# A change to a kernel

A Trainium2 kernel in raw Bass. Each change is traced through the code before it is run; then its result is given, and at the end why.

## The inputs

From the reference program:

~~~python
D_MODEL = 1024
BATCH = 1
SEQ = 256
DEPTH = 1
HEAD_DIM = 64
A_HEADS = 8
B_HEADS = 8
N_SELF_HEADS = A_HEADS + B_HEADS
W_A = A_HEADS * HEAD_DIM
W_B = B_HEADS * HEAD_DIM
MOBA_BLOCK = 256
MOBA_TOPK = 3
MOBA_Q_CHUNK = 64
Q_BLOCK = 128
DSA_KV_RANK = 256
IDX_HEADS = 8
IDX_DIM = 32
DSA_TOPK = 256
REL_BUCKETS = 32
REL_MAX_DIST = 128
X_HEADS = 4
W_X = X_HEADS * HEAD_DIM
MEM_LEN = 256
N_GROUPS = 4
EXPERTS_PER_GROUP = 8
N_EXPERTS = N_GROUPS * EXPERTS_PER_GROUP
EXPERT_TOPK = 2
D_EXPERT = 512
MOE_BLOCK = 256
EPS = 1e-6
NEG = -1e30
OFF_AQ = 0
OFF_AK = OFF_AQ + W_A
OFF_AV = OFF_AK + W_A
OFF_BQ = OFF_AV + W_A
OFF_CKV = OFF_BQ + W_B
OFF_IQ = OFF_CKV + DSA_KV_RANK
OFF_IK = OFF_IQ + IDX_HEADS * IDX_DIM
OFF_IW = OFF_IK + IDX_DIM
OFF_GA = OFF_IW + IDX_HEADS
OFF_GB = OFF_GA + D_MODEL
IN_COLS = OFF_GB + D_MODEL
kernel_name = 'hybrid_moba_dsa_hmoe_block'
_drawn_inputs = setup_inputs
def setup_inputs(seed: int = 0) -> dict:
    key = jax.random.key(seed)
    ks = jax.random.split(key, 26)
    def nrm(k, shape, scale):
        return jax.random.normal(k, shape, jnp.float32) * scale
    def gain(k, shape):
        return 1.0 + 0.02 * jax.random.normal(k, shape, jnp.float32)
    L = DEPTH
    return {
        'x': nrm(ks[0], (BATCH, SEQ, D_MODEL), 1.0),
        'mem': nrm(ks[1], (BATCH, MEM_LEN, D_MODEL), 1.0),
        'rel_bias': nrm(ks[2], (REL_BUCKETS, N_SELF_HEADS), 0.5),
        'final_norm': gain(ks[3], (D_MODEL,)),
        'norm_mix': gain(ks[4], (L, D_MODEL)),
        'w_in': nrm(ks[5], (L, D_MODEL, IN_COLS), D_MODEL ** -0.5),
        'ckv_norm': gain(ks[6], (L, DSA_KV_RANK)),
        'w_uk': nrm(ks[7], (L, DSA_KV_RANK, W_B), DSA_KV_RANK ** -0.5),
        'w_uv': nrm(ks[8], (L, DSA_KV_RANK, W_B), DSA_KV_RANK ** -0.5),
        'w_oa': nrm(ks[9], (L, W_A, D_MODEL), W_A ** -0.5),
        'w_ob': nrm(ks[10], (L, W_B, D_MODEL), W_B ** -0.5),
        'w_out': nrm(ks[11], (L, D_MODEL, D_MODEL), D_MODEL ** -0.5),
        'norm_x': gain(ks[12], (L, D_MODEL)),
        'mem_norm': gain(ks[13], (L, D_MODEL)),
        'wq_x': nrm(ks[14], (L, D_MODEL, W_X), D_MODEL ** -0.5),
        'wk_x': nrm(ks[15], (L, D_MODEL, W_X), D_MODEL ** -0.5),
        'wv_x': nrm(ks[16], (L, D_MODEL, W_X), D_MODEL ** -0.5),
        'wo_x': nrm(ks[17], (L, W_X, D_MODEL), W_X ** -0.5),
        'norm_moe': gain(ks[18], (L, D_MODEL)),
        'w_group': nrm(ks[19], (L, D_MODEL, N_GROUPS), D_MODEL ** -0.5),
        'b_group': nrm(ks[20], (L, N_GROUPS), 0.01),
        'w_router': nrm(ks[21], (L, D_MODEL, N_EXPERTS), D_MODEL ** -0.5),
        'b_router': nrm(ks[22], (L, N_EXPERTS), 0.01),
        'w1': nrm(ks[23], (L, N_EXPERTS, D_MODEL, D_EXPERT), D_MODEL ** -0.5),
        'w3': nrm(ks[24], (L, N_EXPERTS, D_MODEL, D_EXPERT), D_MODEL ** -0.5),
        'w2': nrm(ks[25], (L, N_EXPERTS, D_EXPERT, D_MODEL), D_EXPERT ** -0.5),
    }
def setup_inputs(seed=0):
    import zlib
    import numpy as np
    out = dict(_drawn_inputs(seed))
    spreads = {}
    factors = {'final_norm': 9.034,
     'ckv_norm': 4.828,
     'norm_x': 4.887,
     'mem_norm': 4.769,
     'b_group': 33.496,
     'b_router': 43.473,
     'norm_moe': 8.0}
    for name, (base, spread) in spreads.items():
        noise = np.random.default_rng([zlib.crc32(name.encode()), seed]).standard_normal(out[name].shape)
        drawn = base * np.exp(spread * noise) if base else spread * noise
        out[name] = jnp.asarray(drawn.astype(out[name].dtype))
    for name, factor in factors.items():
        out[name] = (out[name] * factor).astype(out[name].dtype)
    return out
~~~

## The kernel

This version passes the check below. Parts that the changes do not touch are left out, as marked.

~~~python
import math
from contextlib import ExitStack
import numpy as np
import concourse.bass as bass
from concourse import mybir
ALU = mybir.AluOpType
ACT = mybir.ActivationFunctionType
AX_X = mybir.AxisListType.X
F32 = mybir.dt.float32
F32R = mybir.dt.float32r
I32 = mybir.dt.int32
P = 128
T, D = 256, 1024
TT = T // P
KD = D // P
HEADS, HD = 8, 64
W_HEADS = HEADS * HD
RANK = 256
IDX_HEADS, IDX_DIM = 8, 32
TOPK = min(256, T // 4)
BUCKETS, MAX_DIST = 32, 128
MEM, X_HEADS = 256, 4
W_X = X_HEADS * HD
GROUPS, PER_GROUP = 4, 8
EXPERTS = GROUPS * PER_GROUP
D_E = 512
FC = D_E // P
N_RT = GROUPS + EXPERTS
EPS = 1e-6
NEG = -1e30
TAKEN = -3e38
SCALE = HD ** -0.5
C_AQ, C_AK, C_AV, C_BQ = (i * W_HEADS for i in range(4))
C_CKV = 4 * W_HEADS
C_IQ = C_CKV + RANK
C_IK = C_IQ + IDX_HEADS * IDX_DIM
C_GA = C_IK + IDX_DIM + IDX_HEADS
C_GB = C_GA + D
SLOTS = 32
SHARE = P // SLOTS
STEPS = EXPERTS // SHARE
ROUNDS = T // SLOTS
RING = 3
MOE_SLOTS = [9, 6, 7, 1, 2, 3, 4, 5, 8, 0, 10]
MOE_RING = len(MOE_SLOTS)
AGAIN_RING = 8
SLOT = 4096
SLICE = SLOT // SHARE
MOE_CHUNKS = 12
UNROLL = 2
TURNS = STEPS // UNROLL
TURN_CHUNKS = UNROLL * MOE_CHUNKS
ALL_UNITS = STEPS * MOE_CHUNKS
K_ID, K_LT, K_ONE, K_CAUSAL = 0, P, 2 * P, 3 * P
K_SLOT = K_CAUSAL + 3 * P
K_N = K_SLOT + SLOTS
# ... lines 57 to 77 left out
JOBS = (["iq", "ikw", "ckv", "ckvT", "aq0", "aq1", "ak0", "ak1", "av0", "av1", "km", "vm"]
# ... lines 79 to 82 left out
CHUNKS = ["ckv_iq", "aq", "ak", "av", "kx_vx", "ga0", "ga1", "uk_uv", "bq", "gb0", "gb1",
          "oa", "ob", "out0", "out1", "qx_ox"]
LAST_JOB = {"ckv_iq": "ckv", "aq": "aq1", "ak": "ak1", "av": "av1", "kx_vx": "vm", "ga0": "ga1", "ga1": "ga3",
            "uk_uv": "vb1", "bq": "bq1", "gb0": "gb1", "gb1": "gb3", "oa": "oa3", "ob": "ob3", "out0": "out1",
            "out1": "out3", "qx_ox": "xo3"}
PARTS = {"uk_uv": 2, "kx_vx": 2, "qx_ox": 2}
assert (len(CHUNKS) - 1) % RING == MOE_SLOTS[-2]
SPLITS = (["iq", "ikw", "ckv", "aq0", "aq1", "ak0", "ak1", "av0", "av1", "km", "vm"] + [f"ga{i}" for i in range(4)]
          + ["bq0", "bq1", "gb0", "gb1", "gb2", "oa0", "gb3", "oa1", "oa2", "oa3"]
          + [f"ob{i}" for i in range(4)] + [f"out{i}" for i in range(4)] + ["qx"])
SLOT_JOBS = [[], ["km", "vm"], ["ga0", "ga1"], ["ga2", "ga3"], ["bq0", "bq1"], ["gb0", "gb1"], ["gb2", "oa0"],
             ["gb3", "oa1"], ["oa2", "oa3"]]
POOL_LOW = ()
IKW = 4 * IDX_DIM + IDX_HEADS
def low_parts(name):
    by_pool = name in POOL_LOW
    return by_pool, sum((n in POOL_LOW) == by_pool for n in SPLITS[:SPLITS.index(name) + 1])
def landed(name):
    c = CHUNKS.index(name)
    return c % RING, 16 * sum(PARTS.get(CHUNKS[i], 1) for i in range(c % RING, c + 1, RING))
def front_parts(s):
    return sum(PARTS.get(CHUNKS[i], 1) for i in range(s, len(CHUNKS), RING)) if s < RING else 0
def unit_landed(q):
    s = MOE_SLOTS[q % MOE_RING]
    return s, 16 * (front_parts(s) + q // MOE_RING + 1)
def again_landed(j):
    i = j % AGAIN_RING
    s = MOE_SLOTS[i]
    first_time = len(range(i, ALL_UNITS, MOE_RING))
    return s, 16 * (front_parts(s) + first_time + j // AGAIN_RING + 1)
def decoder_layer(nc, x, mem, rel_bias, final_norm, norm_mix, w_in, ckv_norm, w_uk, w_uv, w_oa, w_ob,
                  w_out, norm_x, mem_norm, wq_x, wk_x, wv_x, wo_x, norm_moe, w_group, b_group,
                  w_router, b_router, w1, w3, w2, consts, buckets, below, out):
    with ExitStack() as ctx:
        def sb(name, shape, dt=F32):
            return ctx.enter_context(nc.sbuf_tensor(name, shape, dt))
        def sem(name):
            return ctx.enter_context(nc.semaphore(name))
        slots_own = sb("slots_own", [P, RING, SLOT])
        with ExitStack() as early:
            def sb_early(name, shape):
                return early.enter_context(nc.sbuf_tensor(name, shape, F32R))
# ... lines 125 to 131 left out
        x_sb = sb("x_sb", [P, TT, D])
        xn = sb("xn", [P, TT, D])
        with ExitStack() as early:
            h_high, h_low = (early.enter_context(nc.sbuf_tensor(f"h_{p}", [P, KD, T], F32R)) for p in ("high", "low"))
# ... lines 136 to 152 left out
        memory_kv_data = sb("memory_kv_data", [P, D])
# ... lines 154 to 161 left out
        gain = sb("gain", [P, 5, KD])
# ... lines 163 to 168 left out
        rstd = sb("rstd", [P, 6, 2])
# ... lines 170 to 176 left out
        rs = sb("rs", [P, 4, TT])
        rl = sb("rl", [P, TT, GROUPS + EXPERTS])
        wanted = sb("wanted", [P, TT, 2, 8])
        most = sb("most", [P, 1])
        most_i = sb("most_i", [P, 1], I32)
        mem_sb = ga[:].rearrange("p a b -> p (a b)").rearrange("p (t d) -> p t d", t=TT)
        junk = gb
        relu = xn
        relu4 = relu[:].rearrange("p a b -> p (a b)")[:, 0:4 * 3 * P].rearrange("p (h c) -> p h c", h=4)
        bias_rows = probT[0:2 * HEADS, 0, 0, :]
        one_hot = probT[0:BUCKETS, 1, 0, :]
        below_sb = probT[0:2 * HEADS, 1, 1, :]
        iwT = memory_kv_data[0:IDX_HEADS, 0:T]
        ckvT = iqT
        qxT = iqT
        unpicked = score
        oxT = ckvn
        def flat(buf):
            return buf.rearrange("p a b -> p (a b)")
        xprob = flat(ga[:]).rearrange("p (h t m) -> p h t m", h=X_HEADS, t=TT)
        xprobT = flat(gb[:]).rearrange("p (h m t) -> p h m t", h=X_HEADS, m=2)
        rt = flat(gb[:])[:, 0:14 * TT * EXPERTS].rearrange(
            "p (n t e) -> p n t e", n=14, t=TT)
        fgain = memory_kv_data[:]
        xT = ga
# ... lines 202 to 206 left out
        actT = flat(vb[:])[:, 0:D_E].rearrange("p (f s) -> p f s", f=FC)
        selwT = flat(vb[:])[:, D_E:D_E + T]
        sel = iqT[:, 0].rearrange("p (t e s) -> p t e s", t=TT, e=SHARE)
        selw = iqT[:, 1].rearrange("p (t e s) -> p t e s", t=TT, e=SHARE)
        ident = const[:, K_ID:K_ID + P]
        ps = ctx.enter_context(nc.psum_tensor("ps", [P, 8, 512], F32))
        turned = ps[:, 2:6, :].rearrange("p b (k t) -> p (b k) t", k=2)
        bias_dram = nc.dram_tensor("bias_rows_dram", [2 * HEADS, T + P], F32).ap()
        bias_rep = nc.dram_tensor("bias_rep_dram", [2 * HEADS, P, T + P], F32).ap()
        mem_in, ident_in, const_in, gain_in = sem("mem_in"), sem("ident_in"), sem("const_in"), sem("gain_in")
        iq_in = sem("iq_in")
        x_in = [sem(f"x_in{t}") for t in range(TT)]
        gain0_in = sem("gain0_in")
        small_in, tab_in, bias_out, bias_repeated, bias_in, fgain_in = (
            sem("small_in"), sem("tab_in"), sem("bias_out"), sem("bias_repeated"), sem("bias_in"), sem("fgain_in"))
        slot_in = [sem(f"slot_in{i}") for i in range(MOE_RING)]
        chunk_used = sem("chunk_used")
        half_set = sem("half_set")
        squares = [sem(f"squares{t}") for t in range(TT)]
        rstd_set = [sem(f"rstd_set{t}") for t in range(TT)]
        xn_set = [sem(f"xn_set{t}") for t in range(TT)]
        mem_scaled = [sem(f"mem_scaled{t}") for t in range(TT)]
        turn_done = sem("turn_done")
        h_high_set, h_low_set = sem("h_high_set"), sem("h_low_set")
        split_high = sem("split_high")
        low_set = (sem("low_set_v"), sem("low_set_p"))
        o_split, merge_added, merge_high = sem("o_split"), sem("merge_added"), sem("merge_high")
        biasrow_done, biasrow_set = sem("biasrow_done"), sem("biasrow_set")
# ... lines 235 to 270 left out
        def job(name):
            j = JOBS.index(name)
            return j % 2, j // 2 + 1
        def job_computed(eng, name):
            b, n = job(name)
            eng.wait_ge(proj_done[b], n)
            return ps[:, b, :]
        def job_evacuated(eng, name):
            b, n = job(name)
            eng.wait_ge(proj_free[b], n)
        def evacuates(ins, name):
            ins.then_inc(proj_free[job(name)[0]], 1)
        def chunk(name):
            return ring[CHUNKS.index(name) % RING]
        def w512(name):
            return chunk(name).rearrange("p (k n) -> p k n", k=KD)
        def halves(name):
            return chunk(name).rearrange("p (a k n) -> p a k n", a=2, k=KD)
        def weights(name):
            if name in ("iq", "ckv"):
                return "ckv_iq", halves("ckv_iq")[:, ("iq", "ckv").index(name)]
            if name in ("km", "vm"):
                return "kx_vx", halves("kx_vx")[:, ("km", "vm").index(name)]
            if name == "qx":
                return "qx_ox", halves("qx_ox")[:, 0]
            stem, i = name[:-1], int(name[-1])
            if stem in ("oa", "ob"):
                return stem, chunk(stem).rearrange("p (k n) -> p k n", k=4)[:, :, 256 * i:256 * i + 256]
            c = f"{stem}{i // 2}" if stem in ("ga", "gb", "out") else stem
            return c, w512(c)[:, :, 256 * (i % 2):256 * (i % 2) + 256]
        def part(buf, name):
            k, n = (KD, IKW) if name == "ikw" else weights(name)[1].shape[1:]
            return buf[:, SPLITS.index(name) % 2, 0:k * n].rearrange("p (k n) -> p k n", k=k)
        def pieces(name, buf):
            dst = part(buf, name)
            if name != "ikw":
                return [(weights(name)[1], dst)]
            keys = w_ikw[:, :, 0:IDX_DIM].unsqueeze(2).to_broadcast([P, KD, 4, IDX_DIM])
            return [(keys, dst[:, :, 0:4 * IDX_DIM].rearrange("p k (j d) -> p k j d", j=4)),
                    (w_ikw[:, :, IDX_DIM:], dst[:, :, 4 * IDX_DIM:])]
        def chunk_landed(eng, name):
            s, v = landed(name)
            eng.wait_ge(slot_in[s], v)
        def weights_landed(eng, name):
            if name == "ikw":
                eng.wait_ge(ikw_in, 16)
            elif name == "iq":
                eng.wait_ge(iq_in, 16)
            else:
                chunk_landed(eng, weights(name)[0])
        def weights_split(eng, name):
            by_pool, n = low_parts(name)
            eng.wait_ge(low_set[by_pool], n)
        def low_weights(eng, name):
            eng.wait_ge(split_high, SPLITS.index(name) + 1)
            for (src, low), (_, high) in zip(pieces(name, w_low), pieces(name, w_high)):
                m = eng.tensor_tensor(low, src, high.bitcast(F32), ALU.subtract)
            m.then_inc(low_set[low_parts(name)[0]], 1)
        w_in2, w_out2 = w_in[0], w_out[0]
        block = ctx.enter_context(nc.Block())
        @block.sync
        def _(sp):
            def cols(c0, n):
                return w_in2.rearrange("(p k) n -> p k n", k=KD)[:, :, c0:c0 + n]
            def chunk_done(name):
                if name in SPLITS:
                    weights_split(sp, SPLITS[SPLITS.index(name) - 1])
                    weights_split(sp, name)
                else:
                    job_computed(sp, name)
            def fill(name, parts):
                c = CHUNKS.index(name)
                if c >= RING:
                    chunk_done(LAST_JOB[CHUNKS[c - RING]])
                at = 0
                for src in parts:
                    n = src.shape[1] * src.shape[2]
                    dst = chunk(name)[:, at:at + n].rearrange("p (k n) -> p k n", n=src.shape[2])
                    sp.dma_start(dst, src).then_inc(slot_in[c % RING], 16)
                    at += n
            x_v = x[0].rearrange("(t p) d -> p t d", p=P)
            sp.dma_start(x_sb[:, 0, :], x_v[:, 0, :]).then_inc(x_in[0], 16)
            sp.dma_start(x_sb[:, 1, :], x_v[:, 1, :]).then_inc(x_in[1], 16)
            sp.dma_start(ident, consts[:, 0:P]).then_inc(ident_in, 16)
            sp.dma_start(gain[:, 0, :], norm_mix[0].rearrange("(p k) -> p k", k=KD)).then_inc(gain0_in, 16)
            sp.dma_start(halves("ckv_iq")[:, 0], cols(C_IQ, 256)).then_inc(iq_in, 16)
            sp.dma_start(w_ikw, cols(C_IK, IDX_DIM + IDX_HEADS)).then_inc(ikw_in, 16)
            sp.dma_start(rel_sb[:], rel_bias).then_inc(tab_in, 16)
            sp.dma_start(one_hot, buckets).then_inc(tab_in, 16)
            sp.dma_start(below_sb, below).then_inc(tab_in, 16)
            sp.dma_start(halves("ckv_iq")[:, 1], cols(C_CKV, 256)).then_inc(slot_in[0], 16)
            sp.dma_start(mem_sb, mem[0].rearrange("(t p) d -> p t d", p=P)).then_inc(mem_in, 16)
            sp.dma_start(const[:, P:], consts[:, P:]).then_inc(const_in, 16)
            sp.dma_start(gain_c[:], ckv_norm[0].rearrange("(p k) -> p k", k=2)).then_inc(gain_in, 16)
            with nc.allow_non_contiguous_dma(reason="gains of 1024 numbers, once"):
                sp.dma_start(gain[:, 1, :], mem_norm[0].rearrange("(k p) -> p k", p=P)).then_inc(gain_in, 16)
            fill("aq", [cols(C_AQ, 512)])
            fill("ak", [cols(C_AK, 512)])
            with nc.allow_non_contiguous_dma(reason="gains of 1024 numbers, once"):
                sp.dma_start(gain[:, 2, :], norm_x[0].rearrange("(k p) -> p k", p=P)).then_inc(small_in, 16)
                sp.dma_start(gain[:, 4, :], norm_moe[0].rearrange("(k p) -> p k", p=P)).then_inc(small_in, 16)
                sp.dma_start(w_rt[:, :, 0:GROUPS], w_group[0].rearrange("(k p) n -> p k n", k=KD)).then_inc(small_in, 16)
            sp.dma_start(w_rt[:, :, GROUPS:], w_router[0].rearrange("(k p) n -> p k n", k=KD)).then_inc(small_in, 16)
            sp.dma_start(gain[:, 3, :], norm_moe[0].rearrange("(p k) -> p k", k=KD)).then_inc(small_in, 16)
            sp.dma_start(b_rt[:, 0:GROUPS], b_group.to_broadcast([P, GROUPS])).then_inc(small_in, 16)
            sp.dma_start(b_rt[:, GROUPS:], b_router.to_broadcast([P, EXPERTS])).then_inc(small_in, 16)
# ... lines 377 to 400 left out
            def load_unit(matrix, expert, s, signal):
                src = expert_weights[matrix][:, bass.ds(expert, 1), :]
                sp.dma_start(ring[s].unsqueeze(1), src).then_inc(signal, 16)
            def load_slice(matrix, expert, i, n, s, signal):
                src = expert_weights[matrix][:, expert:expert + SHARE, i * n:(i + 1) * n]
                sp.dma_start(ring[s].rearrange("p (e n) -> p e n", e=SHARE), src).then_inc(signal, 16)
            def load(q):
                step, j = q // MOE_CHUNKS, q % MOE_CHUNKS
                s = MOE_SLOTS[q % MOE_RING]
                if step == 0 and j < 8:
                    load_slice(j % 2, 0, j // 2, SLICE, s, slot_in[s])
                elif step == STEPS - 1 and j >= 8:
                    load_slice(2, step * SHARE, j - 8, SLICE, s, slot_in[s])
                else:
                    load_unit(j // SHARE, step * SHARE + j % SHARE, s, slot_in[s])
# ... lines 416 to 434 left out
            def load_again(turn, expert):
                for j in range(TURN_CHUNKS):
                    sp.wait_ge(chunk_used, sp.snap(turn * TURN_CHUNKS + (ALL_UNITS + j - AGAIN_RING + 1)))
                    sp.sem_inc(chunk_asked, 1)
                    e = sp.snap(expert + (j // MOE_CHUNKS * SHARE + j % SHARE))
                    s, _ = again_landed(j)
                    load_unit(j % MOE_CHUNKS // SHARE, e, s, slot_in[s])
# ... lines 442 to 449 left out
            for t in range(TT):
                sp.wait_ge(out_set[t], 1)
                sp.dma_start(out_v[:, t, :], xn[:, t, :]).then_inc(out_written, 16)
            sp.wait_ge(out_written, 16 * TT)
        @block.tensor
        def _(pe):
            def turn(src, ready):
                for t in range(TT):
                    pe.wait_ge(ready[t], 1)
                    for b in range(4):
                        for k in range(2 * b, 2 * b + 2):
                            m = pe.transpose(turned[:, k, t * P:(t + 1) * P], src[:, t, k * P:(k + 1) * P], ident)
                        if t == TT - 1:
                            m.then_inc(turn_done, 1)
            def turn_residual(b):
                pe.wait_ge(resid_set, b + 1)
                for k in range(2 * b, 2 * b + 2):
                    for t in range(TT):
                        m = pe.transpose(turned[:, k, t * P:(t + 1) * P], x_sb[:, t, k * P:(k + 1) * P], ident)
                m.then_inc(turn_done, 1)
            h = (h_high, h_low)
            def h_ready(n):
                def ready(k):
                    if k % 2 == 0:
                        pe.wait_ge(h_low_set, 4 * n + k // 2 + 1)
                return ready
            def begin(name):
                b, n = job(name)
                if n > 1:
                    pe.wait_ge(proj_free[b], n - 1)
                return ps[:, b, :]
            def end(ins, name):
                ins.then_inc(proj_done[job(name)[0]], 1)
            def columns(name, w, src, blocks, width):
                o = begin(name)
                kk = w.shape[1]
                for i, c in enumerate(blocks):
                    for k in range(kk):
                        m = pe.matmul(o[:, i * width:(i + 1) * width], w[:, k, c * P:(c + 1) * P], src[:, k, :],
                                      start=(k == 0), stop=(k == kk - 1))
                end(m, name)
                return m
            def rows(name, w, src, tiles, c0, n):
                o = begin(name)
                kk = w.shape[1]
                for i, t in enumerate(tiles):
                    for k in range(kk):
                        m = pe.matmul(o[:, i * n:(i + 1) * n], src[:, k, t * P:(t + 1) * P], w[:, k, c0:c0 + n],
                                      start=(k == 0), stop=(k == kk - 1))
                end(m, name)
                return m
            def split_columns(name, src, ready=None):
                o = begin(name)
                weights_split(pe, name)
# ... lines 504 to 513 left out
                end(m, name)
            def split_rows(name, src, ready=None):
                o = begin(name)
                weights_split(pe, name)
                wh, wl = part(w_high, name), part(w_low, name)
                for t in range(TT):
                    for k in range(KD):
                        if ready and t == 0:
                            ready(k)
                        for j, (w, x_) in enumerate(((wh, src[0]), (wl, src[0]), (wh, src[1]))):
                            m = pe.matmul(o[:, t * 256:(t + 1) * 256], x_[:, k, t * P:(t + 1) * P], w[:, k, :],
                                          start=(k + j == 0), stop=(k == KD - 1 and j == 2))
                end(m, name)
            pe.wait_ge(ident_in, 16)
            turn(xn, xn_set)
            pe.wait_ge(tab_in, 48)
            m = pe.matmul(ps[0:2 * HEADS, 7, 0:3 * P], rel_sb[:], one_hot, start=True, stop=True)
            m.then_inc(biasrow_done, 1)
            o = begin("iq")
            wh, wl = part(w_high, "iq"), part(w_low, "iq")
            for j, (w, x_) in enumerate(((wh, h_high), (wl, h_high), (wh, h_low))):
                if j == 1:
                    weights_split(pe, "iq")
                for k in range(KD):
                    if k % 2 == 0 and j != 1:
                        pe.wait_ge((h_high_set, None, h_low_set)[j], k // 2 + 1)
                    for i in range(2):
                        m = pe.matmul(o[:, i * T:(i + 1) * T], w[:, k, i * P:i * P + P], x_[:, k, :],
# ... lines 542 to 554 left out
            def index_logits(b):
                for h in range(4):
                    q = 32 * h
                    pe.matmul(ps[:, 2 + h, 0:P], iqT[q:q + 32, b, 0:P], ikT[q:q + 32, 0:P], start=True, stop=True)
                    m = pe.matmul(ps[:, 2 + h, P:3 * P], iqT[q:q + 32, b, P:T], ikT[q:q + 32, :],
                                  start=True, stop=True)
                m.then_inc(idx_done, 1)
# ... lines 562 to 602 left out
            def turn_probs(n):
                pe.wait_ge(prob_set, n + 1)
                if n >= 1:
                    pe.wait_ge(o_split, n)
                for h in range(2):
                    if n >= 1:
                        pe.wait_ge((probT_copied_a, probT_copied_v)[h], n)
                    for c in range(3):
                        m = pe.transpose(ps[:, 6 + h, c * P:(c + 1) * P], logit[:, n % 2, h, c * P:(c + 1) * P], ident)
                    m.then_inc(probT_done, 1)
# ... lines 613 to 631 left out
            def latent():
                job_evacuated(pe, "ckvT")
                chunk_landed(pe, "uk_uv")
                w = chunk("uk_uv")[:, 0:2048].rearrange("p (a k n) -> p a k n", a=2, k=2)
                columns("kb0", w[:, 0], ckvT, (0, 1), T)
                columns("kb1", w[:, 0], ckvT, (2, 3), T)
                rows("vb0", w[:, 1], ckvT, (0,), 0, 512)
                rows("vb1", w[:, 1], ckvT, (1,), 0, 512)
# ... lines 640 to 658 left out
            def merged_ready(k):
                if k % 2 == 0:
                    pe.wait_ge(merged_set, k // 2 + 1)
# ... lines 662 to 697 left out
            def turn_for_router(i):
                pe.wait_ge(xresid_set, i + 1)
                for j in range(4):
                    k = 4 * (i % 2) + j
                    m = pe.transpose(ps[:, 2 + i, j * P:(j + 1) * P], x_sb[:, i // 2, k * P:(k + 1) * P], ident)
                m.then_inc(xturned, 1)
            def route(t):
                for k in range(KD):
                    if k % 4 == 0:
                        pe.wait_ge(xT_copied, 2 * t + k // 4 + 1)
                    m = pe.matmul(ps[0:N_RT, 6 + t, 0:P], w_rt[:, k, :], xT[:, k, t * P:(t + 1) * P],
                                  start=(k == 0), stop=(k == KD - 1))
                m.then_inc(logitsT_done, 1)
# ... lines 711 to 729 left out
            def start_sum(t):
                for c in range(2):
                    pe.matmul(ps[:, 2 * t + c, :], ident, x_sb[:, t, 512 * c:512 * c + 512],
                              start=True, stop=True, skip_group_check=True)
# ... lines 734 to 742 left out
            pe.matmul(ps[:, 6, 2 * EXPERTS:3 * EXPERTS], one, chosen[:, 1, :], start=False,
                      stop=True).then_inc(count_done, 1)
            start_sum(1)
            pe.wait_ge(count_read, 1)
            for t in range(TT):
                pe.wait_ge(xn_set[t], 2)
            def expert_step(it, unit, slices_in=False, slices_out=False):
                def up_matmul(matrix, k, e, w):
                    return pe.matmul(ps[SLOTS * e:SLOTS * e + SLOTS, 4 + matrix, :],
                                     xeT[:, k, SLOTS * e:SLOTS * e + SLOTS], w,
                                     start=(k == 0), stop=(k == KD - 1), skip_group_check=True)
                def down_matmul(c, f, e, w):
                    return pe.matmul(ps[SLOTS * e:SLOTS * e + SLOTS, 4 + c, :],
                                     actT[:, f, SLOTS * e:SLOTS * e + SLOTS], w,
                                     start=(f == 0), stop=(f == FC - 1), skip_group_check=True)
# ... lines 758 to 826 left out
                def unit(j):
                    s, value = unit_landed(it * MOE_CHUNKS + j)
                    pe.wait_ge(slot_in[s], value)
                    return ring[s]
# ... lines 831 to 834 left out
            with pe.If(fullest > SLOTS):
                with pe.Fori(1, ROUNDS) as r:
                    with pe.If(fullest > r * SLOTS):
                        with pe.Fori(0, TURNS) as g:
                            for u in range(UNROLL):
                                def unit_again(j):
                                    s, value = again_landed(u * MOE_CHUNKS + j)
                                    per_turn = 16 * (TURN_CHUNKS // AGAIN_RING)
                                    pe.wait_ge(slot_in[s], (g + (r - 1) * TURNS) * per_turn + value)
                                    return ring[s]
                                expert_step((g + r * TURNS) * UNROLL + u, unit_again)
            pe.matmul(ps[0:1, 6, 0:1], ident[:, 0:1], ident[:, 0:1], start=True, stop=True).then_inc(moe_done, 1)
        @block.scalar
        def _(act):
            def square(src, n, t, junk, signal):
                return act.activation(junk, src, ACT.Square, accum_out=ssq[:, n, t:t + 1]).then_inc(signal, 1)
            def scaled(src, n, t):
                return act.activation(xn[:, t, :].rearrange("p (k q) -> p k q", k=KD),
                                      src.rearrange("p (q k) -> p k q", k=KD), ACT.Copy, scale=rstd[:, n, t:t + 1])
            def split_turned(n, b, g, high):
                act.wait_ge(turn_done, 4 * n + b + 1)
                for k in range(2 * b, 2 * b + 2):
                    m = act.activation(high[:, k, :], turned[:, k, :], ACT.Copy, scale=gain[:, g, k:k + 1])
                m.then_inc(h_high_set, 1)
            def split_weights(u):
                name = SPLITS[u]
                weights_landed(act, name)
                if u >= 2:
                    job_computed(act, SPLITS[u - 2])
                for src, dst in pieces(name, w_high):
                    m = act.activation(dst, src, ACT.Copy)
                m.then_inc(split_high, 1)
            def after(name):
                u = SPLITS.index(name) + 2
                if u < len(SPLITS):
                    split_weights(u)
            def copy_job(name, dst, src=None):
                o = job_computed(act, name)
                evacuates(act.activation(dst, o if src is None else src(o), ACT.Copy), name)
            act.wait_ge(x_in[0], 16)
            square(x_sb[:, 0, :], 0, 0, xn[:, 0, :], squares[0])
            act.wait_ge(rstd_set[0], 1)
            scaled(x_sb[:, 0, :], 0, 0).then_inc(xn_set[0], 1)
            act.wait_ge(gain0_in, 16)
            split_weights(0)
            for b in range(4):
                split_turned(0, b, 0, h_high)
            split_weights(1)
            act.wait_ge(mem_in, 16)
            square(mem_sb[:, 0, :], 1, 0, junk[:, 0:4, :].rearrange("p a b -> p (a b)"), squares[0])
            copy_job("iq", iqT[:].rearrange("p a b -> p (a b)"))
            after("iq")
            after("ikw")
            act.wait_ge(idx_done, 1)
            act.activation(relu4, ps[:, 2:6, 0:3 * P], ACT.Relu).then_inc(relu_set, 1)
            act.wait_ge(rstd_set[0], 2)
            act.activation(mem_sb[:, 0, :], mem_sb[:, 0, :], ACT.Copy, scale=rstd[:, 1, 0:1]).then_inc(mem_scaled[0], 1)
            act.wait_ge(gain_in, 16 * 2)
            o = job_computed(act, "ckv")
# ... lines 894 to 911 left out
            def pair(buf, i):
                return buf[:, 2 * i:2 * i + 2, :].rearrange("p a b -> p (a b)")
            def by_rows(o):
                return o.rearrange("p (t n) -> p t n", t=TT)
# ... lines 916 to 922 left out
            def exps(n):
                act.wait_ge(max_set, n + 1)
                for h in range(2):
                    for t in range(TT):
                        seg = slice(0, P) if t == 0 else slice(P, 3 * P)
                        j = 2 * h + t
                        m = act.activation(logit[:, n % 2, h, seg], logit[:, n % 2, h, seg], ACT.Exp,
                                           bias=nmax[:, n, j:j + 1], accum_out=esum[:, n, j:j + 1])
                m.then_inc(exp_set, 1)
            def copy_probT(n):
                act.wait_ge(probT_done, 2 * n + 1)
                if n >= 2:
                    act.wait_ge(o_done, n - 1)
                act.activation(probT[:, n % 2, 0, :], ps[:, 6, 0:3 * P], ACT.Copy).then_inc(probT_copied_a, 1)
            def copy_o(n):
                act.wait_ge(o_done, n + 1)
                dst = (oA if n < 4 else oB)[0][:, n % 4, :]
                act.activation(dst.rearrange("p (t c) -> p t c", t=TT), ps[:, 6:8, 3 * P:4 * P],
                               ACT.Copy).then_inc(o_copied, 1)
            def gate_job(branch, i):
                o = job_computed(act, f"{branch}{i}")
                buf = ga if branch == "ga" else gb
                m = act.activation(pair(buf, i), o, ACT.Tanh, scale=0.5)
                evacuates(m, f"{branch}{i}")
# ... lines 947 to 969 left out
            for i in range(4):
                after(f"ob{i}")
                act.wait_ge(merge_added, i + 1)
                act.activation(pair(h_high, i), pair(ga, i), ACT.Copy).then_inc(merge_high, 1)
            act.wait_ge(small_in, 16 * 7)
            for i in range(4):
# ... lines 976 to 981 left out
            def cross_exp(h):
                act.wait_ge(xmax_set, h + 1)
                for t in range(TT):
                    m = act.activation(xprob[:, h, t, :], ps[:, 2 + h, t * MEM:(t + 1) * MEM], ACT.Exp,
                                       scale=qscale[:, t:t + 1], bias=xnmax[:, h, t:t + 1],
                                       accum_out=xsum[:, h, t:t + 1])
                m.then_inc(xexp_set, 1)
            def cross_copy(h):
                act.wait_ge(xpT_done, h + 1)
                act.activation(xprobT[:, h].rearrange("p a b -> p (a b)"), ps[:, 6, :], ACT.Copy).then_inc(xpT_copied_a, 1)
            cross_exp(0)
            cross_exp(1)
# ... lines 994 to 999 left out
            for i in range(4):
                act.wait_ge(xturned, i + 1)
                act.activation(xT[:, 4 * (i % 2):4 * (i % 2) + 4, (i // 2) * P:(i // 2 + 1) * P],
                               ps[:, 2 + i, :].rearrange("p (k t) -> p k t", k=4), ACT.Copy).then_inc(xT_copied, 1)
                if i == 2:
                    square(x_sb[:, 0, :], 3, 0, xn[:, 0, :], squares[0])
            act.wait_ge(logitsT_done, 1)
            act.activation(rlT[:, 0:P], ps[0:N_RT, 6, 0:P], ACT.Copy).then_inc(logitsT_copied, 1)
            act.wait_ge(logitsT_done, 2)
            act.activation(rlT[:, P:T], ps[0:N_RT, 7, 0:P], ACT.Copy).then_inc(logitsT_copied, 1)
            act.wait_ge(rstd_set[0], 4)
            scaled(x_sb[:, 0, :], 3, 0).then_inc(xn_set[0], 1)
            act.wait_ge(rstd_set[1], 4)
            scaled(x_sb[:, 1, :], 3, 1).then_inc(xn_set[1], 1)
            act.wait_ge(rexp_asked, 1)
            act.activation(rt[:, 7], rt[:, 10], ACT.Exp)
            act.activation(rt[:, 13, :, 0:GROUPS], rt[:, 12, :, 0:GROUPS], ACT.Exp).then_inc(rexp_set, 1)
            def expert_step(it):
                act.wait_ge(selwT_done, it + 2)
                act.wait_ge(added, it + 1)
                act.activation(selwT, ps[:, 7, 0:T], ACT.Copy).then_inc(selwT_copied, 1)
                act.wait_ge(chunk_used, it * MOE_CHUNKS + 8)
                act.wait_ge(act_set, it + 1)
                act.activation(silu_sb, ps[:, 4, :].rearrange("p (q f) -> p f q", f=FC), ACT.Silu).then_inc(silu_set, 1)
                act.wait_ge(y_left_done, it + 1)
                act.activation(y_sb[:, 0:512], ps[:, 4, :], ACT.Copy).then_inc(y_copied_a, 1)
            for signal in (selwT_copied, y_copied_a):
                act.sem_inc(signal, 1)
# ... lines 1028 to 1042 left out
            act.wait_ge(frstd_set, 2)
            act.activation(xn[:, 1, :], xn[:, 1, :], ACT.Copy, scale=rstd[:, 5, 1:2]).then_inc(out_set[1], 1)
        @block.vector
        def _(dve):
            steps = [0]
            def mark(ins):
                steps[0] += 1
                ins.then_inc(dve_step, 1)
            def then(ins):
                mark(ins)
                dve.wait_ge(dve_step, steps[0])
            def wait_marked():
                dve.wait_ge(dve_step, steps[0])
            def square(src, n, junk):
                dve.tensor_tensor_reduce(junk, src, src, 1.0, 0.0, ALU.mult, ALU.add,
                                         ssq[:, n, 1:2]).then_inc(squares[1], 1)
            def scaled(src, n):
                return dve.tensor_scalar(xn[:, 1, :].rearrange("p (k q) -> p k q", k=KD),
                                         src.rearrange("p (q k) -> p k q", k=KD), rstd[:, n, 1:2], None, ALU.mult)
            def split_turned(i, b, g, high, low):
                dve.wait_ge(h_high_set, 4 * i + b + 1)
                for k in range(2 * b, 2 * b + 2):
                    m = dve.scalar_tensor_tensor(low[:, k, :], turned[:, k, :], gain[:, g, k:k + 1],
                                                 high[:, k, :].bitcast(F32), ALU.mult, ALU.subtract)
                m.then_inc(h_low_set, 1)
            def after(name):
                u = SPLITS.index(name) + 2
                if u < len(SPLITS) and SPLITS[u] not in POOL_LOW:
                    low_weights(dve, SPLITS[u])
            dve.memset(half[:], -0.5).then_inc(half_set, 1)
            dve.memset(wanted[:], -TAKEN)
            dve.wait_ge(x_in[1], 16)
            square(x_sb[:, 1, :], 0, xn[:, 1, :])
            dve.wait_ge(rstd_set[1], 1)
            scaled(x_sb[:, 1, :], 0).then_inc(xn_set[1], 1)
            dve.wait_ge(gain0_in, 16)
            low_weights(dve, SPLITS[0])
            for b in range(4):
                split_turned(0, b, 0, h_high, h_low)
            low_weights(dve, SPLITS[1])
            dve.wait_ge(tab_in, 48)
            dve.wait_ge(biasrow_done, 1)
            dve.tensor_tensor(bias_rows, ps[0:2 * HEADS, 7, 0:3 * P], below_sb, ALU.add).then_inc(biasrow_set, 1)
            dve.wait_ge(mem_in, 16)
            square(mem_sb[:, 1, :], 1, junk[:, 4:8, :].rearrange("p a b -> p (a b)"))
            after("iq")
            o = job_computed(dve, "ikw")
            dve.tensor_scalar(iwT, o[0:IDX_HEADS, T:2 * T], IDX_HEADS ** -0.5 * IDX_DIM ** -0.5, None, ALU.mult)
            evacuates(dve.tensor_copy(ikT[:], o[:, 0:T]), "ikw")
            after("ikw")
            dve.wait_ge(rstd_set[1], 2)
            dve.tensor_scalar(mem_sb[:, 1, :], mem_sb[:, 1, :], rstd[:, 1, 1:2], None, ALU.mult).then_inc(mem_scaled[1], 1)
            dve.wait_ge(gain_in, 16 * 2)
            dve.wait_ge(const_in, 16)
# ... lines 1097 to 1132 left out
            def logits(n):
# ... lines 1134 to 1142 left out
                dve.scalar_tensor_tensor(buf[:, :, 0:P], ps[:, b0:b0 + 2, 0:P], SCALE,
                                         bias[:, 2 * n:2 * n + 2, P:T], ALU.mult, ALU.add).then_inc(s_read, 1)
                dve.wait_ge(s_read, n + 1)
                if n >= 4:
                    then(dve.tensor_tensor(buf, buf, unpicked[:].unsqueeze(1).to_broadcast([P, 2, 3 * P]), ALU.add))
                dve.tensor_reduce(nmax[:, n, 0:4:2], buf[:, :, 0:P], AX_X, ALU.max, negate=True)
                dve.tensor_reduce(nmax[:, n, 1:4:2], buf[:, :, P:3 * P], AX_X, ALU.max, negate=True).then_inc(max_set, 1)
            def normalise(n):
                dve.wait_ge(exp_set, n + 1)
                then(dve.reciprocal(erec[:, n, :], esum[:, n, :]))
                for h in range(2):
                    for t in range(TT):
                        m = dve.tensor_scalar(logit[:, n % 2, h, segs[t]], logit[:, n % 2, h, segs[t]],
                                              erec[:, n, 2 * h + t:2 * h + t + 1], None, ALU.mult)
                m.then_inc(prob_set, 1)
            def copy_probT(n):
                dve.wait_ge(probT_done, 2 * n + 2)
                if n >= 2:
                    dve.wait_ge(o_done, n - 1)
                dve.tensor_copy(probT[:, n % 2, 1, :], ps[:, 7, 0:3 * P]).then_inc(probT_copied_v, 1)
            def split_o(n):
                dve.wait_ge(o_copied, n + 1)
                high, low = oA if n < 4 else oB
                dve.tensor_tensor(low[:, n % 4, :].rearrange("p (t c) -> p t c", t=TT), ps[:, 6:8, 3 * P:4 * P],
                                  high[:, n % 4, :].bitcast(F32).rearrange("p (t c) -> p t c", t=TT),
                                  ALU.subtract).then_inc(o_split, 1)
            def pair(buf, i):
                return buf[:, 2 * i:2 * i + 2, :].rearrange("p a b -> p (a b)")
# ... lines 1171 to 1202 left out
            def add_residual(name, part_x, signal, shaped=lambda o: o):
                o = job_computed(dve, name)
                evacuates(dve.tensor_tensor(part_x, shaped(o), part_x, ALU.add), name)
                job_evacuated(dve, name)
                dve.sem_inc(signal, 1)
            dve.wait_ge(small_in, 16 * 7)
            dve.tensor_tensor(w_rt[:], w_rt[:], gain[:, 4, :].unsqueeze(2).to_broadcast([P, KD, N_RT]),
                              ALU.mult).then_inc(router_set, 1)
            for i in range(4):
                add_residual(f"out{i}", x_sb[:, :, 256 * i:256 * i + 256], resid_set,
# ... lines 1213 to 1218 left out
            for t in range(TT):
                dve.wait_ge(rstd_set[t], 3)
            dve.tensor_scalar(qscale[:], rstd[:, 2, :], SCALE, None, ALU.mult).then_inc(qscale_set, 1)
            dve.wait_ge(qscale_set, 1)
            def cross_max(h):
                dve.wait_ge(xs_done, h + 1)
                then(dve.tensor_reduce(xnmax[:, h, :], ps[:, 2 + h, :].rearrange("p (t m) -> p t m", t=TT), AX_X,
                                       ALU.max, negate=True))
                dve.tensor_tensor(xnmax[:, h, :], xnmax[:, h, :], qscale[:], ALU.mult).then_inc(xmax_set, 1)
            def cross_normalise(h):
                dve.wait_ge(xexp_set, h + 1)
                then(dve.reciprocal(xrec[:, h, :], xsum[:, h, :]))
                for t in range(TT):
                    m = dve.tensor_scalar(xprob[:, h, t, :], xprob[:, h, t, :], xrec[:, h, t:t + 1], None, ALU.mult)
                m.then_inc(xprob_set, 1)
            def cross_copy(h):
                dve.wait_ge(xpT_done, h + 1)
                dve.tensor_copy(xprobT[:, h].rearrange("p a b -> p (a b)"), ps[:, 7, :]).then_inc(xpT_copied_v, 1)
# ... lines 1237 to 1250 left out
            for t in range(TT):
                dve.wait_ge(rstd_set[t], 4)
                dve.wait_ge(logits_done, t + 1)
                m = dve.scalar_tensor_tensor(rl[:, t, :], ps[:, 6 + t, P:P + N_RT], rstd[:, 3, t:t + 1], b_rt[:],
# ... lines 1255 to 1274 left out
            chosen = rt[:, 8]
            dve.tensor_scalar(chosen, picked, TAKEN / 2, None, ALU.is_lt).then_inc(routed, 1)
            dve.tensor_tensor(rt[:, 12, :, 0:GROUPS], group, wanted[:, :, 0, 0:1].to_broadcast([P, TT, GROUPS]),
                              ALU.subtract)
# ... lines 1279 to 1291 left out
            dve.scalar_tensor_tensor(place, ps[:, 6, 0:2 * EXPERTS].rearrange("p (t e) -> p t e", t=TT), 1.0,
                                     rt[:, 8], ALU.add, ALU.mult).then_inc(moved, 1)
            dve.tensor_reduce(most[:], ps[:, 6, 2 * EXPERTS:3 * EXPERTS], AX_X, ALU.max).then_inc(count_read, 1)
            dve.wait_ge(count_read, 1)
            dve.tensor_copy(most_i[:], most[:]).then_inc(most_set, 1)
            slots = const[:, K_SLOT:K_SLOT + SLOTS].unsqueeze(1).unsqueeze(1).to_broadcast([P, TT, SHARE, SLOTS])
            def expert_step(it, experts, r):
# ... lines 1299 to 1303 left out
                dve.tensor_tensor(selw, sel, weight[:, :, experts].unsqueeze(3).to_broadcast([P, TT, SHARE, SLOTS]),
                                  ALU.mult).then_inc(sel_set, 1)
                for b in range(2):
                    dve.wait_ge(xe_done, it * 2 + b + 1)
                    dve.tensor_tensor(xeT[:, 4 * b:4 * b + 4, :], ps[:, 6 + b, :].rearrange("p (k s) -> p k s", k=4),
                                          gain[:, 3, 4 * b:4 * b + 4].unsqueeze(2).to_broadcast([P, 4, P]),
                                      ALU.mult).then_inc(xe_copied, 1)
                dve.wait_ge(silu_set, it + 1)
                dve.wait_ge(actT_done, it + 1)
                dve.tensor_tensor(act_sb, ps[:, 5, :].rearrange("p (q f) -> p f q", f=FC),
                                  silu_sb.rearrange("p (f q) -> p f q", f=FC), ALU.mult).then_inc(act_set, 1)
                dve.wait_ge(actT_done, it + 2)
                dve.tensor_copy(actT.rearrange("p f s -> p (f s)"), ps[:, 6, :]).then_inc(actT_copied, 1)
# ... lines 1317 to 1325 left out
            with dve.If(fullest > SLOTS):
                with dve.Fori(1, ROUNDS) as r:
                    with dve.If(fullest > r * SLOTS):
                        dve.tensor_scalar(place, place, -float(SLOTS), None, ALU.add).then_inc(moved, 1)
                        with dve.Fori(0, TURNS) as g:
                            for u in range(UNROLL):
# ... lines 1332 to 1335 left out
            for t in (1, 0):
                if t == 0:
                    dve.wait_ge(fsq, 1)
                dve.tensor_tensor(xn[:, t, :].rearrange("p (c n) -> p c n", c=2), ps[:, 2 * t:2 * t + 2, :],
                                  fgain.rearrange("p (c n) -> p c n", c=2), ALU.mult).then_inc(gained, 1)
            dve.wait_ge(gained, 2)
            dve.wait_ge(frstd_set, 1)
            dve.tensor_scalar(xn[:, 0, :], xn[:, 0, :], rstd[:, 5, 0:1], None, ALU.mult).then_inc(out_set[0], 1)
        @block.gpsimd
        def _(pool):
            steps = [0]
            def inverse_rms(n, t, width, signal):
                steps[0] += 1
                pool.tensor_scalar(var[:, n, t], ssq[:, n, t], 1.0 / width, EPS, ALU.mult, ALU.add).then_inc(pool_step, 1)
                pool.wait_ge(pool_step, steps[0])
                pool.tensor_tensor(rstd[:, n, t], var[:, n, t], half[:, t], ALU.pow).then_inc(signal, 1)
            def of_d_model(n):
                for t in range(TT):
                    pool.wait_ge(squares[t], n + 1)
                    inverse_rms(n, slice(t, t + 1), D, rstd_set[t])
            pool.wait_ge(half_set, 1)
            of_d_model(0)
            of_d_model(1)
            pool.wait_ge(csq_done, 2)
            inverse_rms(4, slice(0, 2), RANK, crstd_set)
            def finish_gates(buf, branch):
                for i in range(4):
                    job_evacuated(pool, f"{branch}{i}")
                pool.tensor_scalar(buf[:], buf[:], 0.5, 0.5, ALU.mult, ALU.add).then_inc(gates_set, 1)
            finish_gates(ga, "ga")
            finish_gates(gb, "gb")
            of_d_model(2)
            of_d_model(3)
            for t in range(TT):
                pool.wait_ge(fsq, t + 1)
                inverse_rms(5, slice(t, t + 1), D, frstd_set)
NAMES = ["x", "mem", "rel_bias", "final_norm", "norm_mix", "w_in", "ckv_norm", "w_uk", "w_uv", "w_oa", "w_ob",
         "w_out", "norm_x", "mem_norm", "wq_x", "wk_x", "wv_x", "wo_x", "norm_moe", "w_group", "b_group",
         "w_router", "b_router", "w1", "w3", "w2"]
def kernel(**inputs):
    import concourse.bacc as bacc
    from concourse.bass_utils import run_bass_kernel_spmd
    nc = bacc.Bacc("TRN2", target_bir_lowering=False, num_devices=1, dynamic_dma_scratch_size=1024)
    arrays = {name: np.ascontiguousarray(inputs[name]) for name in NAMES}
    arrays["consts"], arrays["buckets"], arrays["below"] = shape_constants()
    args = [nc.dram_tensor(f"in_{n}", a.shape, mybir.dt.from_np(a.dtype), kind="ExternalInput").ap()
            for n, a in arrays.items()]
    out = nc.dram_tensor("out", (1, T, D), F32, kind="ExternalOutput").ap()
    decoder_layer(nc, *args, out)
    r = run_bass_kernel_spmd(nc, [{f"in_{n}": a for n, a in arrays.items()}], core_ids=[0])
    return r.results[0]["out"]
~~~

## The check

Each version is built for the chip and then run in the instruction-level simulator with its race detector on. The run must end, and the outputs must be finite and agree with the reference within bounds. A version can fail by a data race, a semaphore race, a deadlock, NaN or inf, wrong values, a read of memory that it has not written, or a refusal by the build. The simulator fills memory that was never written with NaN and refuses most reads of bytes that still belong to an earlier tile.

## Change 1, to the kernel above

~~~diff
--- before.py
+++ after.py
@@ -186,6 +186,7 @@
         bias_rows = probT[0:2 * HEADS, 0, 0, :]
         one_hot = probT[0:BUCKETS, 1, 0, :]
         below_sb = probT[0:2 * HEADS, 1, 1, :]
+        gain_rows = memory_kv_data[0:KD, 512:512 + P]
         iwT = memory_kv_data[0:IDX_HEADS, 0:T]
         ckvT = iqT
         qxT = iqT
@@ -216,7 +217,7 @@
         mem_in, ident_in, const_in, gain_in = sem("mem_in"), sem("ident_in"), sem("const_in"), sem("gain_in")
         iq_in = sem("iq_in")
         x_in = [sem(f"x_in{t}") for t in range(TT)]
-        gain0_in = sem("gain0_in")
+        gain0_in, gain0_turned, gain0_set = sem("gain0_in"), sem("gain0_turned"), sem("gain0_set")
         small_in, tab_in, bias_out, bias_repeated, bias_in, fgain_in = (
             sem("small_in"), sem("tab_in"), sem("bias_out"), sem("bias_repeated"), sem("bias_in"), sem("fgain_in"))
         slot_in = [sem(f"slot_in{i}") for i in range(MOE_RING)]
@@ -331,7 +332,7 @@
         @block.sync
         def _(sp):
             def cols(c0, n):
-                return w_in2.rearrange("(p k) n -> p k n", k=KD)[:, :, c0:c0 + n]
+                return w_in2.rearrange("(k p) n -> p k n", p=P)[:, :, c0:c0 + n]
             def chunk_done(name):
                 if name in SPLITS:
                     weights_split(sp, SPLITS[SPLITS.index(name) - 1])
@@ -352,7 +353,7 @@
             sp.dma_start(x_sb[:, 0, :], x_v[:, 0, :]).then_inc(x_in[0], 16)
             sp.dma_start(x_sb[:, 1, :], x_v[:, 1, :]).then_inc(x_in[1], 16)
             sp.dma_start(ident, consts[:, 0:P]).then_inc(ident_in, 16)
-            sp.dma_start(gain[:, 0, :], norm_mix[0].rearrange("(p k) -> p k", k=KD)).then_inc(gain0_in, 16)
+            sp.dma_start(gain_rows, norm_mix[0].rearrange("(k p) -> k p", p=P)).then_inc(gain0_in, 16)
             sp.dma_start(halves("ckv_iq")[:, 0], cols(C_IQ, 256)).then_inc(iq_in, 16)
             sp.dma_start(w_ikw, cols(C_IK, IDX_DIM + IDX_HEADS)).then_inc(ikw_in, 16)
             sp.dma_start(rel_sb[:], rel_bias).then_inc(tab_in, 16)
@@ -525,6 +526,10 @@
                                           start=(k + j == 0), stop=(k == KD - 1 and j == 2))
                 end(m, name)
             pe.wait_ge(ident_in, 16)
+            for _ in range(8):
+                pe.matmul(ps[:, 6, 0:P], ident, ident, start=True, stop=True)
+            pe.wait_ge(gain0_in, 16)
+            pe.transpose(ps[:, 7, 3 * P:3 * P + KD], gain_rows, ident[0:KD, 0:KD]).then_inc(gain0_turned, 1)
             turn(xn, xn_set)
             pe.wait_ge(tab_in, 48)
             m = pe.matmul(ps[0:2 * HEADS, 7, 0:3 * P], rel_sb[:], one_hot, start=True, stop=True)
@@ -871,12 +876,13 @@
             def copy_job(name, dst, src=None):
                 o = job_computed(act, name)
                 evacuates(act.activation(dst, o if src is None else src(o), ACT.Copy), name)
-            act.wait_ge(x_in[0], 16)
-            square(x_sb[:, 0, :], 0, 0, xn[:, 0, :], squares[0])
-            act.wait_ge(rstd_set[0], 1)
-            scaled(x_sb[:, 0, :], 0, 0).then_inc(xn_set[0], 1)
-            act.wait_ge(gain0_in, 16)
+            for t in range(TT):
+                act.wait_ge(x_in[t], 16)
+                square(x_sb[:, t, :], 0, t, xn[:, t, :], squares[t])
+            act.wait_ge(rstd_set[1], 1)
+            act.activation(xn[:, 1, :], x_sb[:, 1, :], ACT.Copy, scale=rstd[:, 0, 1:2]).then_inc(xn_set[1], 1)
             split_weights(0)
+            act.wait_ge(gain0_set, 1)
             for b in range(4):
                 split_turned(0, b, 0, h_high)
             split_weights(1)
@@ -1056,9 +1062,6 @@
             def square(src, n, junk):
                 dve.tensor_tensor_reduce(junk, src, src, 1.0, 0.0, ALU.mult, ALU.add,
                                          ssq[:, n, 1:2]).then_inc(squares[1], 1)
-            def scaled(src, n):
-                return dve.tensor_scalar(xn[:, 1, :].rearrange("p (k q) -> p k q", k=KD),
-                                         src.rearrange("p (q k) -> p k q", k=KD), rstd[:, n, 1:2], None, ALU.mult)
             def split_turned(i, b, g, high, low):
                 dve.wait_ge(h_high_set, 4 * i + b + 1)
                 for k in range(2 * b, 2 * b + 2):
@@ -1071,12 +1074,12 @@
                     low_weights(dve, SPLITS[u])
             dve.memset(half[:], -0.5).then_inc(half_set, 1)
             dve.memset(wanted[:], -TAKEN)
-            dve.wait_ge(x_in[1], 16)
-            square(x_sb[:, 1, :], 0, xn[:, 1, :])
-            dve.wait_ge(rstd_set[1], 1)
-            scaled(x_sb[:, 1, :], 0).then_inc(xn_set[1], 1)
-            dve.wait_ge(gain0_in, 16)
+            dve.wait_ge(rstd_set[0], 1)
+            dve.tensor_scalar(xn[:, 0, :], x_sb[:, 0, :], rstd[:, 0, 0:1], None, ALU.mult).then_inc(xn_set[0], 1)
+            dve.wait_ge(gain0_turned, 1)
+            dve.tensor_copy(gain[:, 0, :], ps[:, 7, 3 * P:3 * P + KD]).then_inc(gain0_set, 1)
             low_weights(dve, SPLITS[0])
+            dve.wait_ge(gain0_set, 1)
             for b in range(4):
                 split_turned(0, b, 0, h_high, h_low)
             low_weights(dve, SPLITS[1])
~~~

### Trace

1. The hunks, in order.
   - `gain_rows = memory_kv_data[0:KD, 512:512 + P]`: new view, 8 partitions, columns 512 to 639.
   - Two new semaphores, `gain0_turned` and `gain0_set`.
   - `cols` reads `w_in` as `(k p)` instead of `(p k)`.
   - The `norm_mix` DMA goes to `gain_rows` as `[8, 128]`, not to `gain[:, 0, :]`.
   - PE: eight matmuls into bank 6 columns 0:128, a wait on `gain0_in`, and a transpose into bank 7 columns 384:392, before `turn(xn, xn_set)`.
   - ACT: squares of both x tiles, plain scaling of tile 1, a wait on `gain0_set`.
   - DVE: `scaled` removed, and so are its square of x tile 1 and its `x_in[1]` wait. It gains plain scaling of tile 0, a copy of the turned gain into `gain[:, 0, :]`, and a wait on `gain0_set`.

2. Layout: do activation rows and weight rows still name the same features? `xn` is now unpermuted, so `src[:, t, k * P:(k + 1) * P]` transposes to feature `k*128 + p` on partition p. For k=0, p=5 that is feature 5; for k=3, p=5, 389; for k=7, p=127, 1023. `cols` puts row `k*128 + p` at `[p, k]`. Before, both sides were `p*8 + k`. They agree, and all w_in columns in view (iq, ikw, ckv, aq, ak) come through the same `cols`.

3. Gain: `gain_rows[k, p] = norm_mix[k*128 + p]`. The transpose gives `[p, k]`, which `split_turned` reads as `gain[:, 0, k:k + 1]`. This is the needed value. The MoE path keeps ACT's `scaled` with `(q k)` and `gain[:, 3]` as `(p k)`, unchanged. `gain[:, 1]`, `[:, 2]` and `[:, 4]` were already `(k p)`.

4. Operands of the transpose: input `[8, 128]`, identity `ident[0:KD, 0:KD]` `[8, 8]`, output `[128, 8]`, all fp32, starting at partition 0. K is 8 on both operands. The output takes 32 bytes inside bank 7's 2048. The DVE copy reads fp32 PSUM into SBUF with one PSUM input. The eight warm-up matmuls write 128 fp32 columns, 512 bytes, with `start=True, stop=True`, after `pe.wait_ge(ident_in, 16)`. Nothing reads them, and later bank-6 writes in view come from PE too. The Trainium skill (TensorE page) says matmuls start and complete in program order, so no PE write overtakes another.

5. Does another writer touch `gain_rows`? `iwT` is `memory_kv_data[0:8, 0:256]`, disjoint from 512:640. The buffer's later contents follow projections or late DMAs. The gain transpose completes on PE before any projection completes, so writers behind `proj_done` are ordered. The late `fgain` load is in left-out lines. The bytes are written by the DMA and seen through `gain0_in` 16, its only increment.

6. Squares on tile 1: ACT waits `x_in[1]`, squares `x_sb[:, 1, :]` with junk `xn[:, 1, :]`, and increments `squares[1]` to 1. Pool waits 1, computes `rstd[:, 0, 1:2]` and increments `rstd_set[1]`. ACT waits on that and overwrites `xn[:, 1, :]`. Its own junk write is complete by then, because `squares[1]` fires on completion.

7. Can two increments meet the wait `squares[1] >= 1`? The second is DVE's memory square. It follows `split_turned(0, ...)`, which waits on `h_high_set`, which needs `turn_done`, which needs `xn_set[1]`, which needs `rstd_set[1]`, behind Pool's first wait. Each value therefore has one source. `squares[0]` remains ACT only.

8. Tile 0: DVE waits `rstd_set[0] >= 1`, then reads `x_sb[:, 0, :]` and writes `xn[:, 0, :]`. ACT's junk write there ended before `squares[0]` fired, and Pool passed that on. ACT's `x_in[0]` wait comes earlier in the same chain, so the DMA is ordered too. `xn_set[0]` becomes 1 from DVE. ACT's second increment, for n=3, follows many PE jobs. ACT's `relu4` overwrite of `xn` follows `idx_done`, after the turn.

9. Deadlock: PE needs `ident_in` and `gain0_in`, both from unconditional DMAs. DVE needs `rstd_set[0]`, then `gain0_turned`. ACT's `split_weights(0)` needs `iq_in` and increments `split_high` before its `gain0_set` wait. DVE sets `gain0_set` before `low_weights` waits for `split_high` 1. No cycle forms. The first PE wait on `xn_set[0]` is met by DVE before `gain0_turned` matters.

10. Gain visibility: ACT waits `gain0_set` 1. DVE waits for its own completion too, so the same-engine read of a pointer scalar is covered. Other DMAs into `gain` hit other columns. The removed DVE wait on `gain0_in` is replaced by the PE chain.

11. Bank 7: does the DVE read of columns 384:392 precede PE's next write there? PE runs the gain transpose, `turn` (waits on `xn_set[0]` and `xn_set[1]`), then `pe.wait_ge(tab_in, 48)`, then writes `ps[0:16, 7, 0:384]`. DVE increments `xn_set[0]` before its `tensor_copy`, and `xn_set[1]` comes from ACT without waiting on DVE's copy. PE never waits on `gain0_set`. By semaphores alone the read and the bias matmul are unordered, in one bank and quadrant.

12. How close can they come? Columns 0:384 and 384:392 share no byte, so no value changes and no byte overlap exists. In time, DVE's copy follows the tile 0 scaling, which needs ACT's first square and Pool's first result. The bias matmul needs ACT's second square, Pool's second result, ACT's scaling of 1024 columns and sixteen transposes. The Trainium skill (PSUM page) says collisions arise when two engines access one bank and quadrant at once, and advises guarding by bank. On the expected schedule the 8-column copy is over well before the bias matmul. An ordering test at bank granularity would object; one on bytes or actual simultaneity would not.

13. DVE's removed `scaled`: the n=3 scaling in view is done by ACT for both tiles. No printed DVE line still calls it. The removed `x_in[1]` wait matters to DVE's later `x_sb` accesses, which follow ACT's wait through `h_high_set`.

14. Weighing. Layout, gain, semaphores and operands close. One exposure remains: the bank 7 read beside the bias-row matmul, disjoint in columns and separated by ACT's second square, scaling and the turn, but by no semaphore. That is the riskiest new access; `pe.wait_ge(ready[t], 1)` on `xn_set[1]` keeps it apart in time only. The forecast is a pass, with a data race on the bank as the main alternative.

Verdict before the run: it passes the check (chance of passing: 57 in 100).

### Result

The version failed with a data race.

~~~text
PsumBankConflict: PSUM bank conflict (core 0): PE WRITE(ps) and the earlier DVE READ(ps) both use PSUM bank 7, partitions 0-31, and nothing orders them: the earlier instruction is DVE instruction #4 and engine PE is only synchronized with DVE instructions through #3.
Prior Instruction I-4548 : DVE TensorCopy wait:S[gain0_turned]>=1 out=[dt.float32@gain_set:[[40, 128], [1, 8]]] in=[dt.float32@ps_set+3968:[[4096, 128], [1, 8]]]  update:S[gain0_set]++1
Current Instruction I-565 :  PE Matmult wait:S[tab_in]>=48 out=[dt.float32@ps_set+3584:[[4096, 16], [1, 384]]] in=[dt.float32@slot_mixed_set+2816:[[4096, 32], [1, 384]], dt.float32@rel_sb_set:[[16, 32], [1, 16]]] start_tensor_calc=True stop_tensor_calc=True tile_size=(32, 32) tile_position=(0, 0)  update:S[biasrow_done]++1
~~~

## Trying a fix

Step 11 found it: DVE instruction #4 is the `tensor_copy` of columns 384:392 of bank 7, and the unordered write is the bias-row `Matmult` behind `tab_in`. PE needs a wait on `gain0_set`; after `turn(xn, xn_set)` it delays no transpose.

~~~diff
--- before.py
+++ after.py
@@ -532,4 +532,5 @@
             pe.transpose(ps[:, 7, 3 * P:3 * P + KD], gain_rows, ident[0:KD, 0:KD]).then_inc(gain0_turned, 1)
             turn(xn, xn_set)
+            pe.wait_ge(gain0_set, 1)
             pe.wait_ge(tab_in, 48)
             m = pe.matmul(ps[0:2 * HEADS, 7, 0:3 * P], rel_sb[:], one_hot, start=True, stop=True)
~~~

`gain0_set` rises when the copy completes, so the wait orders the DVE read before PE's bias matmul. The copy needs only `rstd_set[0]` and `gain0_turned`, and PE signals the latter before the wait, so no cycle forms. Its only increment is the one counted. The warm-up matmuls in bank 6 are followed by PE writes in program order. The remaining risk is a second fault in layout or ordering inside left-out lines; a pass is likely. Chance of passing: 88 in 100.

The patched version passed the check.

The pass confirms that the wait on `gain0_set` orders the bank 7 read before the bias-row matmul, and that no other fault of the change stops the check. It cures the fault; it was not run on a chip. It gives up the freedom to start that matmul during the copy. The printed lines show no second place to mend.

## Why change 1 failed

The deciding rule is bank by quadrant, not bytes. The check applies it, and the Trainium skill's PSUM page says that accesses by two engines at once collide there even at disjoint columns. Before the change the gain went by DMA straight into SBUF, so no DVE read of bank 7 came before the bias-row matmul.

On a chip, harm needs the two accesses at the same time. The copy is one short read and sixteen transposes stand between, so overlap looks unlikely in the failing version, but nothing printed forbids it (not run).

The trace in hindsight. Step 12 went wrong. Step 11 had the pair and the missing edge, but step 12 did not decide whether the checker works by bank, and left that open with "one on bytes or actual simultaneity would not". Counting DVE's instructions up to `then_inc(xn_set[0], 1)` would have confirmed the missing edge before the run.

Step 12's "no value changes" is also unfounded. The Trainium skill's PSUM page reports wrong reads and dropped writes from colliding accesses at disjoint columns; for these two accesses, in one bank and quadrant, only separation in time would prevent that.

Step 14 should have ranked this unordered pair as certain for the checker, since the missing edge does not depend on the schedule. The closures of layout, gain, semaphores and deadlock agree with the patched version's pass.

To carry over. When a change parks a small result in a PSUM bank for another engine to read, find the next access to that bank and quadrant by any engine other than the reader, here PE's write, and require a semaphore wait, direct or through a chain or a draining barrier, that covers the read itself, or put one of the two in another bank or quadrant, even when the columns are disjoint and the timing looks generous.
